# A change to a kernel

A Trainium2 kernel in Tile. Each change is traced through the code before it is run; then its result is given, and at the end why.

## The inputs

From the reference program:

~~~python
D_MODEL = 1024
BATCH = 1
SEQ = 2048
DEPTH = 1
N_Q_HEADS = 16
N_KV_HEADS = 2
HEAD_DIM = 64
Q_GROUP = N_Q_HEADS // N_KV_HEADS
ATTN_WIDTH = N_Q_HEADS * HEAD_DIM
KV_WIDTH = N_KV_HEADS * HEAD_DIM
WINDOW = 128
BLOCK = 128
NEG_INF = -1e30
NUM_BUCKETS = 32
MAX_DISTANCE = 128
POOL_WINDOWS = (2, 4, 8, 16)
N_POOL_GROUPS = 4
POOL_WIDTH = D_MODEL
POOL_GROUP_WIDTH = POOL_WIDTH // N_POOL_GROUPS
DEEPNORM_ALPHA = (2 * DEPTH) ** 0.25
DEEPNORM_BETA = (8 * DEPTH) ** -0.25
LN_EPS = 1e-5
SPLITS = (ATTN_WIDTH, KV_WIDTH, KV_WIDTH, ATTN_WIDTH, POOL_WIDTH, POOL_WIDTH, D_MODEL, D_MODEL)
IN_WIDTH = sum(SPLITS)
kernel_name = "hybrid_swa_sink_pool_deepnorm_adaln"
_drawn_inputs = setup_inputs
def setup_inputs(seed: int = 0) -> dict:
    key = jax.random.key(seed)
    ks = jax.random.split(key, 16)
    f32 = jnp.float32
    n = lambda k, shape: jax.random.normal(k, shape, f32)
    return {
        "x": n(ks[0], (BATCH, SEQ, D_MODEL)),
        "c": n(ks[1], (BATCH, D_MODEL)),
        "rel_bias": 0.5 * n(ks[2], (NUM_BUCKETS, N_Q_HEADS)),
        "w_ada": 0.1 * D_MODEL ** -0.5 * n(ks[3], (DEPTH, D_MODEL, 3 * D_MODEL)),
        "b_ada": 0.01 * n(ks[4], (DEPTH, 3 * D_MODEL)),
        "w_in": D_MODEL ** -0.5 * n(ks[5], (DEPTH, D_MODEL, IN_WIDTH)),
        "sinks": n(ks[6], (DEPTH, N_Q_HEADS)),
        "w_pool_mix": POOL_GROUP_WIDTH ** -0.5 * n(ks[7], (DEPTH, N_POOL_GROUPS, POOL_GROUP_WIDTH, POOL_GROUP_WIDTH)),
        "pool_scale": 1.0 + 0.1 * n(ks[8], (DEPTH, POOL_WIDTH)),
        "w_attn_proj": DEEPNORM_BETA * ATTN_WIDTH ** -0.5 * n(ks[9], (DEPTH, ATTN_WIDTH, D_MODEL)),
        "w_pool_proj": DEEPNORM_BETA * POOL_WIDTH ** -0.5 * n(ks[10], (DEPTH, POOL_WIDTH, D_MODEL)),
        "w_out": DEEPNORM_BETA * D_MODEL ** -0.5 * n(ks[11], (DEPTH, D_MODEL, D_MODEL)),
        "ln_gain": 1.0 + 0.02 * n(ks[12], (DEPTH, D_MODEL)),
        "ln_bias": 0.02 * n(ks[13], (DEPTH, D_MODEL)),
    }
def setup_inputs(seed=0):
    import zlib
    import numpy as np
    out = dict(_drawn_inputs(seed))
    spreads = {}
    factors = {'c': 4.439,
     'rel_bias': 8.0,
     'w_ada': 4.447,
     'b_ada': 8.0,
     'sinks': 8.0,
     'pool_scale': 7.063,
     'w_attn_proj': 3.191,
     'ln_gain': 2.89,
     'ln_bias': 2.747}
    for name, (base, spread) in spreads.items():
        noise = np.random.default_rng([zlib.crc32(name.encode()), seed]).standard_normal(out[name].shape)
        drawn = base * np.exp(spread * noise) if base else spread * noise
        out[name] = __import__('jax').numpy.asarray(drawn.astype(out[name].dtype))
    for name, factor in factors.items():
        out[name] = (out[name] * factor).astype(out[name].dtype)
    return out
~~~

## The kernel

This version passes the check below. Parts that the changes do not touch are left out, as marked.

~~~python
import math
from contextlib import ExitStack
from itertools import cycle
import numpy as np
import concourse.bass as bass
import concourse.tile as tile
from concourse import mybir
from concourse.masks import make_identity
from concourse._compat import with_exitstack
F32 = mybir.dt.float32
F32R = mybir.dt.float32r
AF = mybir.ActivationFunctionType
ALU = mybir.AluOpType
PSUM = bass.MemoryType.PSUM
DRAM = bass.MemoryType.DRAM
P = 128
D = 1024
S = 2048
KT = D // P
CH = 512
NCH = S // CH
NB = CH // P
HEADS = 16
HD = 64
WIN = 128
BUCKETS = 32
MAX_DIST = 128
BIG = 1.0e30
# ... lines 29 to 35 stand in the diff
    dist = np.arange(WIN)
    exact = BUCKETS // 2
    d = np.maximum(dist, 1).astype(np.float32)
    large = exact + (
        np.log(d / np.float32(exact)) / np.float32(math.log(MAX_DIST / exact)) * np.float32(BUCKETS - exact)
    ).astype(np.int32)
    return np.where(dist < exact, dist, np.minimum(large, BUCKETS - 1))
class Ordered:
    def __init__(self, tc, engine):
        self.tc, self.engine = tc, engine
# ... lines 46 to 49 left out
def kernel_body(
    ctx: ExitStack,
    tc: tile.TileContext,
    xt: bass.AP,
    xr: bass.AP,
    c: bass.AP,
    ccol: bass.AP,
    relT: bass.AP,
    wadat: bass.AP,
    wada: bass.AP,
    bada: bass.AP,
    win: bass.AP,
    wpt: bass.AP,
    sinks: bass.AP,
    mix: bass.AP,
    pscale: bass.AP,
    wap: bass.AP,
    wpp: bass.AP,
    wout: bass.AP,
    gain: bass.AP,
    lnb: bass.AP,
    out: bass.AP,
):
    nc = tc.nc
    pe, act, dve, pool, sp = (Ordered(tc, e) for e in (nc.tensor, nc.scalar, nc.vector, nc.gpsimd, nc.sync))
    dp = ctx.enter_context(tc.tile_pool(name="dp", bufs=1, space=DRAM))
    cp = ctx.enter_context(tc.tile_pool(name="cp", bufs=1))
    ps = ctx.enter_context(tc.tile_pool(name="ps", bufs=1, space=PSUM))
    wp = ctx.enter_context(tc.tile_pool(name="wp", bufs=1))
    def set_tile(pl, n):
        return pl.tile([P, 4, 2, CH], F32R, tag=f"set_{n}", name=f"set_{n}")
    sets = {n: set_tile(cp, n) for n in ("B11", "T1", "B21")}
    ident = cp.tile([P, P], F32, name="ident")
    mod = cp.tile([P, 24], F32, name="mod")
    nsink = cp.tile([P, HEADS], F32, name="nsink")
    psc = cp.tile([P, KT], F32, name="psc")
    carry = cp.tile([P, KT, 16], F32, name="carry")
    fix = cp.tile([P, 4, 16], F32, name="fix")
    mhalf = cp.tile([P, 1], F32, name="mhalf")
    own = cp.tile([P, 2, P], mybir.dt.int8, name="own")
    v_last = cp.tile([P, P], F32, name="v_last")
# ... lines 91 to 100 stand in the diff
    set_names = ("B11", "T1", "T2", "B21", "T3", "B22", "T4", "B12")
    def set_store(name):
        return {n: dp.tile([2, P, 2, CH], F32, name=f"{name}_{n}") for n in set_names}
    u1_d = set_store("u1")
    wo_d = set_store("wo")
    ain_d = [set_store(f"ain{s}") for s in range(2)]
    pin_d = [set_store(f"pin{s}") for s in range(2)]
    gates_d = {n: dp.tile([2, KT, 2, P, CH], F32, name=f"{n}_d") for n in ("ag", "pg", "ma", "mp")}
    y_d = dp.tile([2, KT, 2, P, CH], F32, name="y_d")
    def cols(t, n):
        return t[:, n * CH : (n + 1) * CH]
    def as32(ap):
        return ap.bitcast(F32)
    def low(engine, dst, src, hi):
        engine.tensor_tensor(dst, src, as32(hi), ALU.subtract)
    def mm(*args, **kw):
        pe.matmul(*args, **kw)
    def mm3(acc, whi, wlo, uhi, ulo, start, stop, **kw):
        mm(acc, whi, uhi, start=start, stop=False, **kw)
        mm(acc, whi, ulo, start=False, stop=False, **kw)
        mm(acc, wlo, uhi, start=False, stop=stop, **kw)
    def bank(tag="mm"):
        return ps.tile([P, CH], F32, tag=tag, bufs={"mm": 4, "lg": 2, "pt": 1, "pv": 1}[tag], name=tag)
    class Pools:
        def __init__(self, name, **bufs):
            self.name, self.bufs, self.turns = name, bufs, {}
        def __enter__(self):
            self.stack = ExitStack()
            self.t = self.stack.enter_context(tc.tile_pool(name=self.name, bufs=1, reuse_waits="tile"))
# ... lines 130 to 132 left out
        def weights(self):
            return wp.tile([P, 4, CH], F32, tag="W", bufs=2, name="W")
        def last(self, own):
            return (self.t if own else wp).tile([P, CH], F32, tag="A22", bufs=2, name="A22")
        def split(self):
            return wp.tile([P, D], F32R, tag="wset", bufs=4, name="w_set")
        def turn_of(self, ring):
            return next(self.turns[ring]) if ring in self.turns else None
        def spare(self, dt=F32, ring="spare"):
            room = self.turn_of(ring)
            if room is not None:
                return room
            return self.t.tile([P, D], dt, tag="spare", bufs=self.bufs["spare"], name="spare")
        def c(self, name="c", dt=F32, tag="c"):
            return self.t.tile([P, CH], dt, tag=tag, bufs=self.bufs[tag], name=name)
        def p(self, name):
            return self.c(name, tag="p")
    def split_set(name, i, src, n=1, eng=None):
        a, d = eng or (nc.scalar, nc.vector)
        t = sets[name]
        dst = t[:, i : i + n]
        hi, lo = dst[:, :, 0, :], dst[:, :, 1, :]
        if n == 1:
            hi, lo = t[:, i, 0, :], t[:, i, 1, :]
        a.copy(hi, src)
        low(d, lo, src, hi)
    def put(q, store, name, i, src):
        q.dma_start(store[name][i // 2, :, i % 2, :], src)
    def sums_to(ph, store, i, load, work=None, eng=pool):
# ... lines 162 to 169 left out
        def sub(out, a, c):
            return lambda: eng.tensor_tensor(x(*out), x(*a), x(*c), ALU.subtract)
        todo = [(0, fetch)]
        if work:
            todo += [(4, lambda: work(b[0], 0)), (5.5, lambda: work(b[1], 1))]
        made = [("B11", (0, 0)), ("B21", (1, 0)), ("B22", (1, 1))] if work else []
        puts = [(5 + 0.6 * n, *x) for n, x in enumerate(made)]
        at = 7.5 if work else 4
# ... lines 178 to 182 left out
        ):
            todo.append((at, sub(out, a, c)))
            puts.append((at + 2.5, name, out))
            at += 1.5
        for at, name, z in puts:
            todo.append((at, lambda name=name, z=z: put(sp, store, name, i, x(*z))))
        return sorted(todo, key=lambda t: t[0])
# ... lines 190 to 194 left out
    class Quad:
        def __init__(self, srcs, consume, ahead=None):
            self.srcs, self.consume, self.ahead = srcs, consume, ahead
        def load(self, ph, own, q=nc.sync, e=nc.gpsimd):
            self.w, self.a22 = ph.weights(), ph.last(own)
            x = self.w
            if len(self.srcs[0].shape) == 3:
                for dst, src, half in ((x[:, 2, :], 1, 0), (self.a22, 1, 1), (x[:, 0, :], 0, 0), (x[:, 3, :], 0, 1)):
                    q.dma_start(dst.rearrange("p (k q) -> p k q", k=4), self.srcs[src][:, 4 * half : 4 * half + 4, :])
                if e is not None:
# ... lines 205 to 209 left out
            if e is not None:
                self.sum1(e)
        def sum1(self, e):
            e.tensor_tensor(self.w[:, 1, :], self.w[:, 2, :], self.a22, ALU.add)
        def mid(self, e=nc.gpsimd):
            x = self.w
            e.tensor_tensor(x[:, 1, :], x[:, 1, :], x[:, 0, :], ALU.subtract)
            e.tensor_tensor(x[:, 2, :], x[:, 0, :], x[:, 2, :], ALU.subtract)
        def late(self, e=nc.gpsimd):
            x = self.w
            e.tensor_tensor(x[:, 3, :], x[:, 3, :], x[:, 1, :], ALU.subtract)
        def first(self):
# ... lines 222 to 234 left out
    def pair_split(ph, raw, a=nc.scalar, d=nc.vector):
# ... lines 236 to 245 left out
    def product(acc, w, name, first=False, i0=0, i1=4):
        t = sets[name]
        hi, lo = w
        for n, (part, u) in enumerate(((hi, 0), (hi, 1), (lo, 0))):
            for i in range(i0, i1):
                mm(
# ... lines 252 to 256 left out
                    skip_group_check=True,
                )
    def front(ph, q, tick, w=None, then=None):
# ... lines 260 to 340 left out
    def fronts(ph, grp, tick):
        early = []
        first = front(ph, grp[0], tick, None, lambda: early.append(pair_split(ph, grp[1].first())))
        return [first, front(ph, grp[1], tick, early[0])]
    def finish_pairs(ph, grp, opened, tick):
# ... lines 346 to 351 left out
        def begin(x):
# ... lines 353 to 384 left out
    def run_due(every=False):
# ... lines 386 to 389 left out
    def ring(ph, groups, opened, hooks, nxt, after, by_pairs=False):
# ... lines 391 to 412 left out
    def steps(hooks, groups, start, todo):
        sizes = [5 * len(g) + 2 * len(n) for g, n in zip(groups, groups[1:] + [[]])]
        for offset, f in todo:
            gi, at = 0, int(start + offset)
# ... lines 417 to 426 left out
    def set_steps(ph, store):
        todo = []
# ... lines 429 to 436 left out
        for at, (_, name, half) in zip(SPLIT_AT, PLAN):
            todo.append((FETCH_AT[name], lambda n=name, h=half: fetch(n, h)))
            todo.append((at, lambda n=name, h=half: split(n, h)))
        return sorted(todo, key=lambda t: t[0])
    def planned(hooks, ph, store, last, pending={}, groups=()):
        if last:
            pending["steps"] = set_steps(ph, store)
        for p, f in pending["steps"]:
            if (p < 14) == last:
                at = (-1, p) if last else (0, p - 14)
                if p < 0:
                    at = (-2, 14 + p) if len(groups) > 1 else (-1, 0)
# ... lines 449 to 465 left out
    def take_q(m, t, src, a=nc.scalar, d=nc.vector):
# ... lines 467 to 470 left out
        for h in range(2):
            r, o = h * HD, (1 - h) * HD
            d.scalar_tensor_tensor(
                x[o : o + HD, h, :], src[r : r + HD, :], -0.125, as32(x[r : r + HD, h, :]), ALU.mult, ALU.subtract
# ... lines 475 to 481 left out
    def gate_quad(s, name, base, m, kind):
        def consume(ph, mi, t, src):
            g = ph.c("sig")
            if kind:
                nc.scalar.activation(g, src, AF.Silu)
                if kind == "scaled":
                    nc.vector.tensor_scalar(g, g, psc[:, m + mi : m + mi + 1], None, ALU.mult)
            else:
                nc.scalar.copy(g, src)
            defer(2, lambda: sp.dma_start(gates_d[name][s, m + mi, t], g))
        return Quad((win[base + m], win[base + m + 1]), consume)
    def wide(ph, i):
        return ph.t.tile([P, D], F32, tag=f"wide{i}", bufs=1, name=f"wide{i}")
    def gates_ahead(name, s, m, raw):
        g = {}
        def ahead(ph, turn):
            for mi, t in (((0, 0), (1, 1)), ((0, 1), (1, 0)))[turn]:
                x = g[mi, t] = ph.c("g")
                sp.dma_start(x, gates_d[name][s, m + mi, t])
                if raw:
                    wait = {(0, 0): 2, (1, 1): 3, (0, 1): 2, (1, 0): 4}[mi, t]
                    defer(wait, lambda x=x: nc.scalar.activation(x, x, AF.Sigmoid))
        return g, ahead
    unused = []
    def use_up(left=0):
        while len(unused) > left:
            unused.pop(0)()
# ... lines 509 to 513 left out
    def attn_quad(s, m):
        g, ahead = gates_ahead("ma", s, m, True)
        def consume(ph, mi, t, src):
# ... lines 517 to 519 left out
            dve.tensor_tensor(ta[k][:, t * CH : (t + 1) * CH], src, g.pop((mi, t)), ALU.mult)
        return Quad((wap[m], wap[m + 1]), two_behind(consume), ahead)
    def pool_quad(s, m):
        gates, ahead = gates_ahead("mp", s, m, True)
        def consume(ph, mi, t, src):
            g = gates.pop((mi, t))
            dve.tensor_tensor(g, src, g, ALU.mult)
            dst = ta[m + mi][:, t * CH : (t + 1) * CH]
            dve.tensor_tensor(dst, g, dst, ALU.add)
            defer(1, lambda: sp.dma_start(y_d[s, m + mi, t], dst))
# ... lines 530 to 535 left out
    def norm_row(ph, row, z):
        def small(name):
            return ph.t.tile([P, 1], F32, tag=name, bufs=2, name=name)
        total, mean, down, rs = (small(x) for x in ("total", "mean", "down", "rs"))
        def sums():
            act.activation(z, z, AF.Copy, accum_out=total)
        def squares():
            dve.tensor_scalar(mean, total, 1.0 / D, None, ALU.mult)
            dve.tensor_scalar(down, total, -1.0 / D, None, ALU.mult)
            act.activation(ph.spare(), z, AF.Square, bias=down, accum_out=rs)
        def power():
            dve.tensor_scalar(rs, rs, 1.0 / D, EPS, ALU.mult, ALU.add)
            pool.tensor_tensor(rs, rs, mhalf, ALU.pow)
            dve.scalar_tensor_tensor(z, z, mean, vec["gain"], ALU.subtract, ALU.mult)
        def scale():
            dve.scalar_tensor_tensor(z, z, rs, vec["lnb"], ALU.mult, ALU.add)
# ... lines 552 to 554 left out
        if row < 12:
            for at, f in ((1, sums), (2, squares), (3, power), (4, scale), (6, store)):
                defer(at, f)
            return
        sums()
        for at, f in ((1, squares), (2, power), (3, scale), (3, store)):
            defer(at, f)
    def last_stats(row, n, zn):
        nc.vector.bn_stats(carry[:, row - 12, 6 * n : 6 * n + 6], zn)
    def last_norm(row, z):
        st, mv, rs = (carry[:, row - 12, a:b] for a, b in ((0, 12), (12, 14), (14, 15)))
        nc.vector.bn_aggr(mv, st)
        nc.vector.tensor_scalar(rs, mv[:, 1:2], EPS, None, ALU.add)
        nc.gpsimd.tensor_tensor(rs, rs, mhalf, ALU.pow)
        nc.vector.scalar_tensor_tensor(z, z, mv[:, 0:1], vec["gain"], ALU.subtract, ALU.mult)
# ... lines 570 to 572 left out
        for row, z, rs in ending[::-1]:
            for n, q in enumerate((nc.sync, nc.scalar)):
                zn = cols(z, n)
                nc.vector.scalar_tensor_tensor(zn, zn, rs, cols(vec["lnb"], n), ALU.mult, ALU.add)
# ... lines 577 to 580 left out
    def out_quad(k):
        def consume(ph, mi, n, src):
# ... lines 583 to 586 left out
            nc.vector.scalar_tensor_tensor(zn, zn, ALPHA, src, ALU.mult, ALU.add)
# ... lines 588 to 590 left out
                if row > 13:
                    last_norm(row, z)
                else:
                    norm_row(ph, row, z)
        return Quad(tuple(y_row(k + i) for i in range(2)), consume)
    def turn_v(ph, s, t, vt):
        nonlocal dv
        if t == 0:
            dv = kvp.tile([P, 2 * NB, P], F32R, tag="dv", name="dv")
        vtp = bank(("pt", "pv")[t]).rearrange("p (b a d) -> p b a d", b=NB, a=2)
# ... lines 601 to 623 stand in the diff
            rows = slice(kv * HD, kv * HD + HD)
            dst = kvp.tile([P, 2, CH], F32R, tag="dv", name="k1") if kv else kk[:, :, c0 : c0 + CH]
            for half in (kv, 1 - kv):
                to = slice(half * HD, half * HD + HD)
                nc.scalar.copy(dst[to, 0, :], kp[rows, :])
                low(nc.vector, dst[to, 1, :], kp[rows, :], dst[rows, 0, :])
            if kv:
                sp.dma_start(k_d[s, :, :, c0 : c0 + CH], as32(dst))
            elif s == 0 and t == 1:
                sp.dma_start(k_end_d, as32(dst[:, :, CH - P :]))
# ... lines 634 to 644 stand in the diff
            if len(ds) == 0:
                continue
            t0, t1 = WIN - 1 - int(ds[-1]), WIN - int(ds[0])
            assert t1 - t0 == len(ds)
            for a in range(2):
                pool.tensor_scalar(
                    et[:, a, t0:t1], rel[:, b : b + 1].to_broadcast([HEADS, t1 - t0]), -1.0, None, ALU.mult
                )
        pool.dma_start(e_d, room[0:HEADS, D : D + ET])
    def spread_bias(j):
        act.dma_start(e_rep[:, 2 * j : 2 * j + 2, :], e_d[2 * j : 2 * j + 2, :].partition_broadcast(P))
    def attention(ph, s, fills, post, opened):
        tp = ph.t
        run_due(True)
        quads = [q for _, _, q in fills] + post
        K = len(fills)
        def ld(name, src, bufs):
            x = tp.tile([P, CH], F32, tag=name, bufs=bufs, name=name)
# ... lines 663 to 686 stand in the diff
            for x in ready:
                x[2]()
        def pool_sums(m, t, acc):
            g = m // 2
            w = POOL_W[g]
            vb = tp.tile([P, 16 + CH], F32, tag="vb", bufs=2, name="vb")
            act.copy(vb[:, 16:], acc)
            act.copy(vb[:, 0:16], carry[:, m, :])
            act.copy(carry[:, m, :], acc[:, CH - 16 :])
            cur, k, c0 = vb, 1, 16
            while k < w:
                last = 2 * k == w
                lo_t = 16 - (w - 2 * k)
                if last:
                    nx = tp.tile([P, CH], F32, tag="fin", bufs=2, name="fin")
                    dst = nx
                else:
                    nx = tp.tile([P, 16 + CH], F32, tag=f"nxt{k % 3}", bufs=1, name="nxt")
                    dst = nx[:, lo_t:]
                pool.tensor_tensor(dst, cur[:, lo_t:], cur[:, lo_t - k : 16 + CH - k], ALU.add)
                cur, k = nx, 2 * k
            if s == 0 and t == 0:
                pool.tensor_tensor(cur[:, 0:16], cur[:, 0:16], fix[:, g, :], ALU.mult)
            return cur, vb[:, 16:]
        pool_free, free_b = [-9, -9], [0]
        def keep_raw(store, m, t, x):
            put(sp, store, (("B11", "B12"), ("B21", "B22"))[m % 2][t], m // 2, x)
        def take_p(m, t, acc):
            n = max(now_n[0], pool_free[1] + 1, pool_free[0] + 3)
            pool_free[:] = pool_free[1], n
            wait = 1 if POOL_W[m // 2] < 8 else 2
# ... lines 718 to 727 stand in the diff
                pool.tensor_tensor(p, p, pg, ALU.mult)
                later(n + wait + 1, lambda: keep_raw(pin_d[s], m, t, p))
            later(n + wait, second)
            if own:
                free_b[0] = n
            if n == now_n[0]:
                first()
            else:
                later(n, first)
        def take_gate(name, m, t, src, kept):
            x = src
            if not kept:
                x = tp.tile([P, CH], F32, tag="raw", bufs=1, name="raw")
                act.copy(x, src)
            later(now_n[0], lambda: sp.dma_start(gates_d[name][s, m, t], x))
        def take(x, mi, t, src, kept=False):
# ... lines 744 to 746 left out
            elif kind == "q":
                n = 8 * (m - 2 + mi) + NB * t + NB - 1
                if kept and n > now_n[0]:
                    later(n, lambda: take_q(m + mi, t, src, act, dve))
# ... lines 751 to 764 left out
        for x, (kind, m, _) in enumerate(fills):
            if kind == "mix" and POOL_W[m // 2] >= 8:
                on_dve |= {(x, "T3"), (x, "T4"), (x + 1, "T2"), (x + 1, "T3")}
        def split(i):
# ... lines 769 to 774 left out
            act.copy(hi, q.block(name))
            low(dve if name == "T1" or (x, name) in on_dve else pool, lo, q.block(name), hi)
            if name == "T1":
                q.mid(pool)
            elif name == "B21":
                q.late(pool)
        def begun(i):
            x, name = seq[i]
            if name == "T1":
                st[x][1] = bank()
                if x < K:
                    later(free_b[0], lambda: seed(x))
                    if free_b[0] < now_n[0]:
                        run_coming()
            if name == "B11":
                st[x] = [bank(), None, None, None]
# ... lines 791 to 796 left out
        def seed(x):
            st[x][2] = bank()
            act.copy(st[x][2], st[x][0])
        def ended(i):
# ... lines 801 to 804 left out
            if name == "T1":
                p5 = st[x][3] = tp.tile([P, CH], F32, tag="p5", bufs=2, name="p5")
                act.copy(p5, b)
            elif name == "B21":
                take(x, 0, 0, a)
            elif name == "B22":
                take(x, 0, 1, b)
            elif name == "T4":
# ... lines 813 to 815 left out
        def close():
            while closing:
                x, name = closing.pop()
                _, b, c, p5 = st[x]
                dve.tensor_tensor(b if name == "T2" else p5, c, p5, ALU.add)
        def filling():
            for i, (x, name) in enumerate(seq):
# ... lines 823 to 825 left out
                w = made.pop(i)
# ... lines 827 to 833 left out
        def score_mms(j, b, q, x):
            k0 = P if s == 0 and b == 0 else 0
            lg = bank("lg").rearrange("p (h k) -> p h k", h=2)
            for h in range(2):
                for hl in range(2):
                    mm(
                        lg[:, h, k0:],
                        x[:, h, q * P : (q + 1) * P],
                        kk[:, hl, b * P + k0 : (b + 2) * P],
                        start=hl == 0,
# ... lines 844 to 860 stand in the diff
        bts = {0: bias_tile(0)}
        for i in (-3, -2):
            for j in splits.get(i, ()):
                split(j)
        seed(0)
        act.activation(warm, mhalf, AF.Exp)
        p5 = st[0][3] = tp.tile([P, CH], F32, tag="p5", bufs=2, name="p5")
        act.copy(p5, st[0][1])
        for j in splits.get(-1, ()):
            split(j)
        def sums_between(n0, i):
            for offset, f in [(0, rooms), *sums_to(ph, ain_d[s], i, load_raw(ain_d[s], i), eng=dve)]:
                later(n0 + math.ceil(offset / 2), f)
        def rooms():
            ph.turns["spare"] = iter([kvp.tile([P, D], F32, tag=f"qs0{t}", name=f"room{t}") for t in range(2)])
# ... lines 876 to 882 stand in the diff
            j, t, b = n // U, n // NB % 2, n % NB
# ... lines 884 to 926 stand in the diff
                    dve.tensor_tensor_reduce(
                        L[:, h, 0:P],
                        both[:, h],
                        bt[:, h],
                        1.0,
                        nsink[:, 2 * j + h : 2 * j + h + 1],
                        ALU.add,
                        ALU.min,
                        nm[:, h : h + 1],
                    )
                    act.activation(
                        L[:, h, 0 : P + 1],
                        L[:, h, 0 : P + 1],
# ... lines 940 to 983 stand in the diff
        run_coming(True)
        result = []
        for x, q in enumerate(post):
            result.append([*st[K + x][:2], None, pair_split(ph, q.second())[::-1]])
            q.late()
        return result
    make_identity(nc, ident)
    nc.gpsimd.memset(own, 1)
    nc.gpsimd.affine_select(
        out=own, in_=own, compare_op=ALU.is_ge, fill=0.0, base=0, pattern=[[0, 2], [-1, P]], channel_multiplier=1
# ... lines 994 to 997 left out
    for g, w in enumerate(POOL_W):
# ... lines 999 to 1002 left out
    def fold_parts(ph, g):
# ... lines 1004 to 1010 left out
        def split(half):
            if half == 0:
                for n in ("mhi", "mlo"):
                    m.append(ph.t.tile([P, CH], F32R, tag="mix", bufs=2, name=n))
                act.copy(m[0], r[0])
                low(dve, m[1], r[0], m[0])
            w[:] = rooms["fold"]
            act.copy(w[0], r[1 + half])
            low(dve, w[1], r[1 + half], w[0])
        accs = []
        def fold(half):
            mhi, mlo = m
            hi, lo = w
            for i in range(0, 4, 2):
                acc = bank("pt" if i else "pv").rearrange("p (e c) -> p e c", e=2)
                accs.append((4 * half + i, acc))
                for e in range(2):
                    for ct in range(2):
                        a0 = ct * CH + (i + e) * P
                        cols = slice(ct * 256, (ct + 1) * 256)
                        mm3(acc[:, e], hi[:, a0 : a0 + P], lo[:, a0 : a0 + P], mhi[:, cols], mlo[:, cols], ct == 0, ct == 1)
        def keep():
            for k, acc in accs:
                st = ph.c("st").rearrange("p (m e d) -> p m e d", m=2, e=2)
                act.copy(st.rearrange("p m e d -> p e m d"), acc.rearrange("p e (m d) -> p e m d", m=2))
                dst = wmix_d[2 * g : 2 * g + 2, :, k : k + 2, :].rearrange("m p k d -> p m k d")
                sp.dma_start(dst, st)
# ... lines 1038 to 1047 left out
    def modulate(u, k):
        act.activation(u, u, AF.Identity, bias=mod[:, k : k + 1], scale=mod[:, KT + k : KT + k + 1])
    def gate_quads(s):
        kv, turn = kv_quad(s)
        g = {}
        for name, base, kind in (("ag", TAG, "silu"), ("pg", TPG, "scaled"), ("ma", TMA, "raw"), ("mp", TMP, "raw")):
            for m in range(0, KT, 2):
                g[name, m] = gate_quad(s, name, base, m, "" if (name, m) in (("mp", 4), ("mp", 6)) else kind)
        def row(name, *ms):
            return [g[name, m] for m in ms]
        ring_groups = [row("ag", 0, 2), row("ag", 4, 6), row("pg", 0, 2), [kv, q_quad(0)], row("pg", 4, 6)]
        x = {n: [mk(m) for m in range(0, KT, 2)] for n, mk in (("mix", mix_quad), ("q", q_quad))}
# ... lines 1060 to 1066 left out
    def gate_modulation(ph, m, cb):
# ... lines 1068 to 1071 left out
        def work():
            dve.tensor_tensor_reduce(
                wa[0], wa[0], cb, 1.0, mod[:, m : m + 1], ALU.mult, ALU.add, mod[:, m : m + 1]
            )
        return (0, fetch), (3, work)
    def head(ph, plan0):
        ct = ph.t.tile([P, KT], F32, tag="ct", bufs=1, name="ct")
        sg = ph.t.tile([P, KT], F32, tag="sg", bufs=1, name="sg")
        cb = ph.t.tile([P, D], F32, tag="cb", bufs=1, name="cb")
        kq, kk_room, vv_room = rooms_of("head")
        early = [cp.tile([P, 4 * D], F32, tag=f"set_{n}", name=f"head_{n}") for n in ("B22", "T3", "T4")]
        places = [t[:, i * D : (i + 1) * D] for t in early for i in range(4)] + kq
# ... lines 1084 to 1086 left out
        sp.dma_start(cb, c.partition_broadcast(P))
        act.dma_start(mod, bada)
        act.dma_start(psc, pscale)
        act.dma_start(nsink, sinks.partition_broadcast(P))
# ... lines 1091 to 1094 left out
        dve.tensor_scalar(mod[:, KT:], mod[:, KT:], 1.0, None, ALU.add)
        xs, ts, sums, starts = {}, {}, {}, []
        def load(k):
            for w, m in zip(ws[k], (k, KT + k)):
                sp.dma_start(w, (wadat if m < KT else wada)[m])
# ... lines 1100 to 1106 left out
            else:
                xs[k] = [cols(vv_room, 0) if k == 5 else ph.c("x"), ph.last(True)]
            for h, x in enumerate(xs[k]):
# ... lines 1110 to 1125 left out
        def parts(name, i, src):
            split_set(name, i, src, eng=(act, dve))
# ... lines 1128 to 1132 left out
        def t1_parts(k):
            hi, lo = sets["T1"][:, k, 0, :], sets["T1"][:, k, 1, :]
            scale = mod[:, KT + k : KT + k + 1]
# ... lines 1136 to 1153 left out
        def begin(x):
# ... lines 1155 to 1260 left out
        dve.tensor_tensor(opened[0][1], opened[0][2], opened[0][4], ALU.add)
# ... lines 1262 to 1265 left out
        for i in range(4):
            parts("T3", i, xs[i][0])
        opened[0].append(pair_split(ph, grp[0].third(), act, dve)[::-1])
        def rest_b22():
            for i in range(4):
                parts("B22", i, xs[4 + i][1])
        def rest_t4():
            dve.tensor_scalar(nsink, nsink, -1.0, None, ALU.mult)
            for i in range(4):
                minus(xs[4 + i][0], xs[4 + i][0], ts[i])
            for i in range(4):
                parts("T4", i, xs[4 + i][0])
        return opened, cb, [rest_b22, rest_t4]
    def turned(hooks, turn, gi):
        for i in range(2):
            hooks.setdefault((gi, 1 + 2 * i), []).append(lambda i=i: turn(i))
    def first_phase(ph, plan0, opened, cb, rest):
        groups, fills, _, turn = plan0
        hooks = {}
        def at(group, pos, f):
            hooks.setdefault((group, pos), []).append(f)
        for g in range(4):
            steps(hooks, groups, (9, 17, 25, 33)[g], fold_parts(ph, g))
        turned(hooks, lambda i: turn(ph, i), 4)
        for j in range(KT):
            at(j // 2, 3 + 5 * (j % 2), lambda j=j: spread_bias(j))
        for i in range(4):
            ks = (i, 4 + i)
            todo = sums_to(
# ... lines 1295 to 1300 left out
            steps(hooks, groups, (5, 18, 31, 47)[i], todo)
        for i in range(8):
            steps(hooks, groups, 6 + 4 * i, gate_modulation(ph, 2 * KT + i, cb))
        at(3, 0, lambda: ph.turns.clear())
        at(0, 4, lambda: groups[0][1].late(dve))
        for n, f in zip((4, 6), rest):
            at(0, n, f)
        opened_by = [q for _, _, q in fills[:2]]
        return ring(ph, groups, opened, hooks, opened_by, lambda tick: [front(ph, opened_by[0], tick)])
    def second_phase(ph, opened, post, plan1):
        groups, fills, _, turn = plan1
        cb = ph.t.tile([P, D], F32, tag="cb", bufs=1, name="cb")
        hooks = {}
        def gate_rows():
            nc.scalar.dma_start(gate_d.rearrange("k p -> p k"), mod[:, 16:24], allow_slow_non_contiguous=True)
            nc.scalar.dma_start(cb, gate_d.rearrange("k p -> (k p)").partition_broadcast(P))
# ... lines 1317 to 1320 left out
        for raw, i in ((ain_d[0], 3), *((pin_d[0], i) for i in range(4))):
            side.append(sums_to(ph, raw, i, load_raw(raw, i)))
        for i in range(4):
            ks = (i, 4 + i)
            side.append(sums_to(
# ... lines 1326 to 1329 left out
                lambda x, r: dve.tensor_tensor(x, x, cb, ALU.mult),
            ))
        ahead, hooks = hooks, {}
        for start, todo in zip((14, 18, 22, 26, 30, 33, 36, 43, 48), side):
            for offset, f in todo:
                at = int(start + offset) - 14
                hooks.setdefault((at // 14, at % 14), []).append(f)
# ... lines 1337 to 1341 left out
        planned(hooks, ph, None, False)
        hooks.setdefault((2, 0), []).append(lambda: ph.turns.clear())
        turned(hooks, lambda i: turn(ph, i), 4)
        opened_by = [q for _, _, q in fills[:2]]
        return ring(ph, groups, opened, hooks, opened_by, lambda tick: [front(ph, opened_by[0], tick)])
    def pairs(make):
        return [[make(m), make(m + 2)] for m in (0, 4)]
    rooms = {}
    kk = vv = dv = None
# ... lines 1351 to 1363 stand in the diff
        return t[:, n * D : (n + 1) * D]
    kv_stack = ExitStack()
    kvp = kv_stack.enter_context(tc.tile_pool(name="kvp", bufs=1))
    def late_sets(pl, *names):
        for n in names:
            sets[n] = set_tile(pl, n)
    plans = [gate_quads(s) for s in range(2)]
    with Pools("g0", spare=2, p=2, c=5) as ph:
        started = head(ph, plans[0])
        kq, k, v = rooms_of("first", F32R)
# ... lines 1374 to 1376 left out
        ph.turns["spare"] = cycle([None, None, *(as32(x) for x in kq[2:])])
# ... lines 1378 to 1388 left out
    with Pools("mix", spare=4, p=2, c=8) as ph:
        for k in range(4, KT):
            ta[k] = wide(ph, k)
        phases = [([plans[1][2]], None)]
        for s in range(2):
            phases.append((pairs(lambda m, s=s: attn_quad(s, m)), ain_d[s]))
            phases.append((pairs(lambda m, s=s: pool_quad(s, m)), pin_d[s]))
        outs = [out_quad(k) for k in range(0, S // P, 2)]
        phases.append(([outs[i : i + 2] for i in range(0, 8, 2)], wo_d))
        every = [(i, gi) for i, (groups, _) in enumerate(phases) for gi in range(len(groups))]
        sides = [{} for _ in phases]
        for n, (raw, i) in enumerate([(ain_d[1], 3), *((pin_d[1], i) for i in range(4))]):
            for offset, f in sums_to(ph, raw, i, load_raw(raw, i)):
                at = int(11 + 14 * n + offset)
                i, gi = every[at // 14]
                sides[i].setdefault((gi, at % 14), []).append(f)
        for i, (groups, store) in enumerate(phases):
# ... lines 1406 to 1413 left out
            else:
                def vectors():
                    for name, src in (("gain", gain), ("lnb", lnb)):
                        vec[name] = wide(ph, len(vec))
                        sp.dma_start(vec[name], src.partition_broadcast(P))
                hooks.setdefault((0, 3), []).append(vectors)
                for at, row in ((1, 2), (1, 3), (5, 4), (5, 5)):
                    hooks.setdefault((0, at), []).append(lambda row=row: load_z(ph, row))
# ... lines 1422 to 1427 left out
_OUT = (S, D)
def kernel(**inputs):
# ... lines 1430 to 1435 left out
    def m_tiles(w, order=range(KT)):
        return w.reshape(KT, P, -1, P)[list(order)].transpose(2, 1, 0, 3).reshape(-1, P, D)
    by_halves = (0, 2, 4, 6, 1, 3, 5, 7)
    pin = 2 * D + 2 * P
    laid = {
        "xt": x.reshape(2, 2, CH, KT, P).transpose(0, 3, 4, 1, 2).reshape(2, KT, P, 2 * CH),
        "xr": x,
        "c": a["c"][0],
        "ccol": a["c"][0].reshape(KT, P).T,
        "relT": a["rel_bias"].T,
        "wadat": m_tiles(a["w_ada"][0][:, : 8 * P]),
        "wada": a["w_ada"][0].T.reshape(24, P, D),
        "bada": a["b_ada"][0].reshape(24, P).T,
        "win": np.concatenate([m_tiles(wi[:, :pin]), m_tiles(wi[:, pin + D :])]),
        "wpt": wi[:, pin : pin + D].T.reshape(4, 2, P, 2, CH).transpose(0, 3, 2, 1, 4).reshape(4, 2, P, D),
        "sinks": a["sinks"][0],
        "mix": a["w_pool_mix"][0].reshape(4, 2, P, 256).transpose(0, 2, 1, 3).reshape(4, P, 512),
        "pscale": a["pool_scale"][0].reshape(KT, P).T,
        "wap": m_tiles(a["w_attn_proj"][0], by_halves),
        "wpp": m_tiles(a["w_pool_proj"][0], by_halves),
        "wout": a["w_out"][0].reshape(KT, P, 2, CH).transpose(0, 2, 1, 3),
# ... lines 1457 to 1461 left out
    for name in _INS:
        v = np.ascontiguousarray(laid[name])
        arrays[f"in_{name}_dram"] = v
        args.append(nc.dram_tensor(f"in_{name}_dram", v.shape, mybir.dt.from_np(v.dtype), kind="ExternalInput").ap())
    args.append(nc.dram_tensor("out_0_dram", _OUT, F32, kind="ExternalOutput").ap())
# ... lines 1467 to 1469 left out
    return r.results[0]["out_0_dram"].reshape(1, S, D)
~~~

## The check

Each version is built for the chip and then run in the instruction-level simulator with its race detector on. The run must end, and the outputs must be finite and agree with the reference within bounds. A version can fail by a data race, a semaphore race, a deadlock, NaN or inf, wrong values, a read of memory that it has not written, or a refusal by the build. The simulator fills memory that was never written with NaN and refuses most reads of bytes that still belong to an earlier tile. Tile gives a tile its slot at its first write; tiles of one tag take their slots in the order in which the code first writes them, while other ready work may be reordered; a deadlock over slots is found when the kernel is built.

## Change 1, to the kernel above

~~~diff
--- before.py
+++ after.py
@@ -29,7 +29,7 @@
 ALPHA = 2.0 ** 0.25
 EPS = 1e-5
 POOL_W = (2, 4, 8, 16)
-ET = 256
+ET = 384
 WIDE = 64
 TQ, TK, TV, TAG, TPG, TMA, TMP = 0, 8, 9, 10, 18, 26, 34
 def buckets():
@@ -91,10 +91,10 @@
     warm = cp.tile([P, 1], F32, name="warm")
     wmix_d = dp.tile([KT, P, KT, P], F32, name="wmix_d")
     k_d = dp.tile([2, P, 2, P + 2 * CH], F32, name="k_d")
-    v_d = dp.tile([2, P, 2 * NB + 1, P], F32, name="v_d")
+    v_d = dp.tile([2, P, 2 * NB, P], F32, name="v_d")
     dv_d = dp.tile([2, P, 2 * NB, P], F32, name="dv_d")
+    r_d = dp.tile([2, 2 * KT, 2 * NB, P], F32, name="r_d")
     k_end_d = dp.tile([P, 2, P], F32, name="k_end_d")
-    v_end_d = dp.tile([P, P], F32, name="v_end_d")
     e_d = dp.tile([HEADS, ET], F32, name="e_d")
     e_rep = dp.tile([P, HEADS, ET], F32, name="e_rep")
     gate_d = dp.tile([KT, P], F32, name="gate_d")
@@ -601,23 +601,19 @@
         for b in range(NB):
             pe.transpose(vtp[:, b].rearrange("p a d -> p (a d)"), vt[:, b * P : (b + 1) * P], ident)
         last = v_last.rearrange("p (a d) -> p a d", a=2)
-        whole, steps = (ph.c(x).rearrange("p (b a d) -> p b a d", b=NB, a=2) for x in ("vw", "vs"))
-        nc.scalar.copy(whole, vtp)
-        nc.gpsimd.tensor_tensor(steps[:, 1:], whole[:, 1:], whole[:, 0 : NB - 1], ALU.subtract)
-        nc.gpsimd.tensor_tensor(steps[:, 0], whole[:, 0], last, ALU.subtract)
-        nc.scalar.copy(last, whole[:, NB - 1])
-        def parts(dst, src):
-            nc.scalar.copy(dst[:, :, 0:HD], src)
-            low(nc.vector, dst[:, :, HD:], src, dst[:, :, 0:HD])
-        for full, src, stored, first in ((vv, vtp, v_d, 1), (dv, steps, dv_d, 0)):
-            blocks = slice(first + NB * t, first + NB * (t + 1))
+        front_of, steps = (ph.c(x).rearrange("p (b a d) -> p b a d", b=NB, a=2) for x in ("vf", "vs"))
+        nc.scalar.copy(front_of[:, 1:], vtp[:, 0 : NB - 1])
+        nc.scalar.copy(front_of[:, 0], last)
+        nc.scalar.copy(last, vtp[:, NB - 1])
+        nc.vector.tensor_tensor(steps, vtp, front_of, ALU.subtract)
+        blocks = slice(NB * t, NB * (t + 1))
+        for full, src, stored in ((vv, front_of, v_d), (dv, steps, dv_d)):
             for kv in range(2):
                 dst = ph.c("v1", F32R).rearrange("p (b d) -> p b d", b=NB) if kv else full[:, blocks]
-                parts(dst, src[:, :, kv, :])
+                nc.scalar.copy(dst[:, :, 0:HD], src[:, :, kv, :])
+                low(nc.vector, dst[:, :, HD:], src[:, :, kv, :], dst[:, :, 0:HD])
                 if kv:
                     sp.dma_start(stored[s, :, blocks], as32(dst))
-                elif s == 0 and t == 1 and first:
-                    sp.dma_start(v_end_d, as32(dst[:, NB - 1]))
     def take_k(ph, s, t, kp):
         c0 = P + t * CH
         for kv in range(2):
@@ -634,11 +630,11 @@
     def load_kv(s):
         if s:
             sp.dma_start(as32(kk[:, :, 0:P]), k_end_d)
-            sp.dma_start(as32(vv[:, 0]), v_end_d)
     def bias_rows():
         room = cp.tile([P, 4 * D], F32, tag="set_T2", name="head_T2")
-        rel, et = room[0:HEADS, 0:BUCKETS], room[0:HEADS, D : D + ET].rearrange("h (a t) -> h a t", a=2)
+        rel, et = room[0:HEADS, 0:BUCKETS], room[0:HEADS, D : D + ET].rearrange("h (a t) -> h a t", a=3)
         act.dma_start(rel, relT)
+        pool.memset(et[:, 2], BIG)
         bk = buckets()
         for b in range(BUCKETS):
             ds = np.nonzero(bk == b)[0]
@@ -663,24 +659,20 @@
             sp.dma_start(x, src)
             return x
         def bias_tile(j):
-            bt = tp.tile([P, 2, P], F32, tag="bt", bufs=2, name="bt")
             e_src = e_rep[:, 2 * j : 2 * j + 2, :]
-            sp.dma_start(bt, bass.AP(e_src.tensor, e_src.offset + P - 1, [[HEADS * ET - 1, P], [ET, 2], [1, P]]))
-            return bt
-        def own_half(out, x, fill, blocks, turned):
-            pool.affine_select(
-                out=out,
-                in_=x,
-                compare_op=ALU.is_ge,
-                fill=fill,
-                base=0,
-                pattern=[[0, 2]] * blocks + [[turned, P]],
-                channel_multiplier=-turned,
-            )
+            def ld_bias(tag, bufs, start):
+                x = tp.tile([P, 2, P], F32, tag=tag, bufs=bufs, name=tag)
+                at = e_src.offset + start + P - 1
+                sp.dma_start(x, bass.AP(e_src.tensor, at, [[HEADS * ET - 1, P], [ET, 2], [1, P]]))
+                return x
+            return ld_bias("bt", 2, 0), None if s else ld_bias("b0", 1, P)
         now_n, coming = [0], []
         def later(n, f):
             coming.append((max(n, now_n[0]), len(coming), f))
         def run_coming(every=False):
+            while coming and every:
+                coming.sort(key=lambda x: x[:2])
+                coming.pop(0)[2]()
             ready = sorted((x for x in coming if every or x[0] <= now_n[0]), key=lambda x: x[:2])
             for x in ready:
                 coming.remove(x)
@@ -718,10 +710,10 @@
             own = (m % 2, t) == (0, 1)
             x = []
             def first():
-                x.append(ld("pg", gates_d["pg"][s, m, t], 2))
                 x.extend(pool_sums(m, t, acc))
+                later(n + wait - 1, lambda: x.append(ld("pg", gates_d["pg"][s, m, t], 1)))
             def second():
-                pg, p, copied = x
+                p, copied, pg = x
                 dve.scalar_tensor_tensor(
                     p, p, 1.0 / POOL_W[m // 2], copied if own else acc, ALU.mult, ALU.subtract
                 )
@@ -844,17 +836,26 @@
                         stop=hl == 1,
                     )
             return lg, k0
-        def turn_mms(L):
-            pt = ps.tile([P, 2, P], F32, tag="pt", bufs=1, name="pt")
-            for h in range(2):
-                pe.transpose(pt[:, h, :], L[:, h, 0:P], ident)
+        def turn_mms(pair):
+            pt = ps.tile([P, 2, 2, P], F32, tag="pt", bufs=1, name="pt")
+            for i, L in enumerate(pair):
+                for h in range(2):
+                    pe.transpose(pt[:, i, h, :], L[:, h, 0:P], ident)
             return pt
-        def value_mms(b, px, pm):
-            pv = bank("pv")[:, 0 : 2 * P].rearrange("p (h q) -> p h q", h=2)
-            todo = [(x[:, u], m[:, b]) for x, m in ((px, dv if pm is None else vv), (pm, dv)) if x is not None for u in range(2)]
-            for n, (x, m) in enumerate(todo):
-                mm(pv, m, x, start=n == 0, stop=n == len(todo) - 1)
-            return pv
+        def value_mms(pv, u, px, v, begin):
+            for i in range(2):
+                b = (u + i) % U
+                if begin and s == 0 and b == 0:
+                    continue
+                for x in range(2):
+                    mm(
+                        pv[:, i],
+                        v[:, b],
+                        px[:, x, i],
+                        start=begin and x == 0 and (i == 0 or (s == 0 and b == 1)),
+                        stop=not begin and i == 1 and x == 1,
+                        skip_group_check=True,
+                    )
         N = KT * 2 * NB
         U = 2 * NB
         load_kv(s)
@@ -876,7 +877,27 @@
         for i, n0 in enumerate((39, 55, 61)):
             sums_between(n0, i)
         fill = filling()
-        lgs, exps, Ls, pvs, outs, ags = {}, {}, {}, {}, {}, {}
+        lgs, Ls, pvs, outs, Rs = {}, {}, {}, {}, {}
+        sums = tp.tile([P, 2 * KT, 2, NB], F32, tag="sums", bufs=1, name="sums")
+        nc.vector.memset(sums, 1.0)
+        rows = tp.tile([P, P], F32, tag="rows", bufs=1, name="rows")
+        def spread_sums(x):
+            rt = ps.tile([P, P], F32, tag="pt", bufs=1, name="rt")
+            pe.transpose(rt, sums.rearrange("p x h b -> p (x h b)"), ident)
+            r = x // 4 * 32
+            act.copy(rows[r : r + 32], rt[r : r + 32])
+            sp.dma_start(r_d[s, x], rows[8 * x : 8 * x + 8])
+            R = tp.tile([P, CH], F32, tag="ag", bufs=1, name="R")
+            for h in range(2):
+                src = r_d[s, x, h * NB : (h + 1) * NB].rearrange("b q -> (b q)")
+                sp.dma_start(R[h * HD : (h + 1) * HD], src.partition_broadcast(HD))
+            return R
+        def close_out(x, o, R):
+            dve.tensor_tensor(o, o, R, ALU.mult)
+            ag = ld("ag", gates_d["ag"][s, x // 2, x % 2], 1)
+            n = now_n[0]
+            later(n + 1, lambda: pool.tensor_tensor(o, o, ag, ALU.mult))
+            later(n + 2, lambda: keep_raw(ain_d[s], x // 2, x % 2, o))
         total, done = 4 * len(seq), 0
         for n in range(N + 3):
             now_n[0] = n
@@ -884,43 +905,24 @@
             if n < N:
                 lgs[n] = score_mms(j, n % U, b, qs[j, t])
             pt = None
-            if n - 2 in Ls:
-                L, k0 = Ls.pop(n - 2)
-                pt = turn_mms(L)
-            if n - 1 in exps:
-                sm = exps[n - 1][2]
-                dve.reciprocal(sm, sm)
+            if n % 2 == 0 and n - 2 in Ls:
+                pt = turn_mms([Ls.pop(n - 2), Ls.pop(n - 1)])
+            if n % NB == 0 and n:
+                dve.reciprocal(sums[:, n // NB - 1], sums[:, n // NB - 1])
+            if n % NB == 1 and n > NB:
+                Rs[n // NB - 1] = spread_sums(n // NB - 1)
             close()
-            if n - 3 in pvs:
-                pv = pvs.pop(n - 3)
-                jj, tt, bb = (n - 3) // U, (n - 3) // NB % 2, (n - 3) % NB
-                if bb == 0:
-                    outs[jj, tt] = tp.tile([P, CH], F32, tag="o", bufs=2, name="o")
-                if bb == 1:
-                    ags[jj, tt] = ld("ag", gates_d["ag"][s, jj, tt], 1)
-                o2 = tp.tile([HD, 2, P], F32, tag="o2", bufs=1, name="o2")
-                act.copy(o2, pv[HD:])
-                for h in range(2):
-                    dve.tensor_tensor(
-                        outs[jj, tt][h * HD : (h + 1) * HD, bb * P : (bb + 1) * P], pv[0:HD, h, :], o2[:, h, :], ALU.add
-                    )
-            if n - 1 in exps:
-                E, e0, sm = exps[n - 1]
-                act.activation(E[:, 0, 0:P], E[:, 0, 0:P], AF.Copy, scale=sm[:, 0:1])
             if pt is not None:
-                px = tp.tile([P, 2, 2, P], F32R, tag="px", bufs=1, name="px")
+                px = tp.tile([P, 2, 2, 2, P], F32R, tag="px", bufs=1, name="px")
                 act.copy(px[:, 0], pt)
             if n < N:
                 lg, c0 = lgs.pop(n)
                 L = tp.tile([P, 2, P + 4], F32, tag="L", bufs=3, name="L")
                 nm = tp.tile([P, 2], F32, tag="nm", bufs=4, name="nm")
-                sm = tp.tile([P, 2], F32, tag="sm", bufs=4, name="sm")
                 act.copy(L[:, :, P], nsink[:, 2 * j : 2 * j + 2])
-                both, bt = lg[:, :, 0:P], bts[j]
+                (bt, b0), both = bts[j], lg[:, :, 0:P]
                 if c0:
-                    both = lg[:, :, P:]
-                    bt = tp.tile([P, 2, P], F32, tag="pm", bufs=1, name="b0")
-                    own_half(bt, bts[j], BIG, 1, -1)
+                    bt, both = b0, lg[:, :, P:]
                 else:
                     dve.copy_predicated(both, own, lg[:, :, P:])
                 for h in range(2):
@@ -940,44 +942,48 @@
                         AF.Exp,
                         bias=nm[:, h : h + 1],
                         scale=-1.0,
-                        accum_out=sm[:, h : h + 1],
+                        accum_out=sums[:, n // NB, h, b : b + 1],
                     )
-                exps[n] = (L, c0, sm)
+                Ls[n] = L
             if pt is not None:
                 low(dve, px[:, 1], pt, px[:, 0])
-                pm = None
-                if not k0:
-                    pm = tp.tile([P, 2, 2, P], F32R, tag="pm", bufs=1, name="pm")
-                    own_half(pm, px, 0.0, 2, 1)
-            if n - 1 in exps:
-                E, e0, sm = exps.pop(n - 1)
-                dve.tensor_scalar(E[:, 1, 0:P], E[:, 1, 0:P], sm[:, 1:2], None, ALU.mult)
-                Ls[n - 1] = (E, e0)
+            if n % 2 == 0 and n - 4 in pvs:
+                pv = pvs.pop(n - 4)
+                x, bb = (n - 4) // NB, (n - 4) % NB
+                if bb == 0:
+                    outs[x] = tp.tile([P, CH], F32, tag="o", bufs=2, name="o")
+                o2 = tp.tile([HD, 2, 2, P], F32, tag="o2", bufs=1, name="o2")
+                act.copy(o2, pv[HD:])
+                for h in range(2):
+                    o = outs[x][h * HD : (h + 1) * HD, bb * P : (bb + 2) * P].rearrange("p (b q) -> p b q", b=2)
+                    dve.tensor_tensor(o, pv[0:HD, :, h, :], o2[:, :, h, :], ALU.add)
+                if bb:
+                    later(n + 1, lambda x=x: close_out(x, outs.pop(x), Rs.pop(x)))
             while done < -(-total * (n + 1) // (N + 3)):
                 next(fill)
                 done += 1
             if pt is not None:
-                pvs[n - 2] = value_mms((n - 2) % U, px, pm)
+                pv = pvs[n - 2] = bank("pv").rearrange("p (i h q) -> p i h q", i=2, h=2)
+                value_mms(pv, n - 2, px, vv, True)
+                pool.affine_select(
+                    out=px, in_=px, compare_op=ALU.is_ge, fill=0.0, base=0, pattern=[[0, 8], [1, P]], channel_multiplier=-1
+                )
+            elif n - 3 in pvs:
+                value_mms(pvs[n - 3], n - 3, px, dv, False)
             run_coming()
             if n % U == 2 and j + 1 < KT:
                 bts[j + 1] = bias_tile(j + 1)
-            for x in [x for x in outs if n == x[0] * U + x[1] * NB + NB + 2]:
-                o = outs.pop(x)
-                pool.tensor_tensor(o, o, ags.pop(x), ALU.mult)
-                later(n + 1, lambda x=x, o=o: keep_raw(ain_d[s], *x, o))
             if n == 28:
                 if s:
                     sp.dma_start(as32(kk[:, :, 0:P]), k_d[0, :, :, 2 * CH :])
                 sp.dma_start(as32(kk[:, :, P : P + CH]), k_d[s, :, :, P : P + CH])
             if n == 30:
-                if s:
-                    sp.dma_start(as32(vv[:, 0]), v_d[0, :, 2 * NB])
-                sp.dma_start(as32(vv[:, 1 : 1 + NB]), v_d[s, :, 1 : 1 + NB])
+                sp.dma_start(as32(vv[:, 0:NB]), v_d[s, :, 0:NB])
                 sp.dma_start(as32(dv[:, 0:NB]), dv_d[s, :, 0:NB])
             if n == 31:
                 sp.dma_start(as32(kk[:, :, P + CH :]), k_d[s, :, :, P + CH :])
             if n == 33:
-                sp.dma_start(as32(vv[:, 1 + NB :]), v_d[s, :, 1 + NB :])
+                sp.dma_start(as32(vv[:, NB:]), v_d[s, :, NB:])
                 sp.dma_start(as32(dv[:, NB:]), dv_d[s, :, NB:])
         for _ in fill:
             pass
@@ -1351,13 +1357,13 @@
     def rooms_of(name, dt=F32):
         q = [kvp.tile([P, D], dt, tag=f"qs{i // 2}{i % 2}", name=f"{name}_qs{i}") for i in range(4)]
         k = kvp.tile([P, 2 * (P + 2 * CH)], F32, tag="kk", name=f"{name}_kk")
-        v = kvp.tile([P, (2 * NB + 1) * P], F32, tag="vv", name=f"{name}_vv")
+        v = kvp.tile([P, 2 * NB * P], F32, tag="vv", name=f"{name}_vv")
         return q, k, v
     def place_kv(ph):
         nonlocal kk, vv
         ph.turns.clear()
         kk = kvp.tile([P, 2, P + 2 * CH], F32R, tag="kk", name="kk")
-        vv = kvp.tile([P, 2 * NB + 1, P], F32R, tag="vv", name="vv")
+        vv = kvp.tile([P, 2 * NB, P], F32R, tag="vv", name="vv")
     def qs_tile(mi, t):
         return kvp.tile([P, 2, CH], F32R, tag=f"qs{mi}{t}", name=f"qs{mi}{t}")
     def cols2(t, n):
~~~

### Trace

1. Hunks in order.
- `ET` 256→384: `e_d`, `e_rep`, `et`.
- DRAM: `v_d` loses a block, `v_end_d` goes, `r_d` [2,16,8,128] is new.
- `turn_v`: `vv` now holds `front_of` (the previous block's V), `dv` holds `steps`.
- `load_kv`/`bias_rows`: no V preload; `et` gains a BIG third.
- `bias_tile` returns (bt, b0); `own_half` goes; `run_coming(True)` drains.
- `take_p`: `pg` loaded later, bufs 2→1.
- `turn_mms`/`value_mms` work on pairs of blocks; banks `pt`, `pv`.
- Loop: `sums`, `rows`, `R`, `close_out`; late normalisation.
- Reloads and rooms: `vv` has 8 blocks.

2. Bias indices. Partition p, key k reads row p at `start + 127 - p + k`. For start 0, k ≤ p lands at 0..127, where t = 127-d gives d = p-k. For k > p it lands in 128..254, giving d = 128+p-k. For start 128, k ≤ p falls in a=1 (d = p-k) and k > p falls in 256..382, which `pool.memset(et[:, 2], BIG)` wrote. The signs match: logits are negated, so +BIG gives exp 0. `b0` has one slot; it is read at n%8=0 and the next is written at n%8=2.

3. `turn_v`. `front_of[:, 1:]` takes blocks 0..2 of `vtp`, `front_of[:, 0]` takes `last`, and then `last` takes block 3. `steps = vtp - front_of` has one PSUM input, which VectorE allows. Is `v_last` set before the first turn? The removed line `whole[:, 0] - last` read it as well, and block 0 of `dv` alone gave block 0's result, so it has to start at zero; its memset is among the lines left out. For s=1, `last` is block 7 of s=0, so `vv[:, 0]` no longer needs the preload.

4. Algebra. Output of block b is E·V(b-1) over all keys plus the k ≤ q part of E times (V(b)-V(b-1)). In `px` the partition is the key; `pattern=[[0, 8], [1, P]], channel_multiplier=-1` keeps q-k ≥ 0. 8·128 = 1024 is the free size of [2,2,2,128], contiguous. The lines do not show how the builder matches a two-dim pattern to that view; counts agree. The dtype and engine are those of the removed mask; it is now in place, after the PE reads that Tile orders before it.

5. Pair loop. n=2: `Ls` 0 and 1 are transposed into one 2 KiB bank; `px` is filled, `value_mms(begin)` runs, then the mask. n=3: `n - 3 in pvs` is true for key 0 and the `dv` half runs with the same `px`. n=4: key 0 is evacuated before `bank("pv")` is taken again; the new `px` comes after the n=3 reads. Middle n=32: pair 30,31 uses blocks 6,7. Last: n=64 takes 62,63, n=65 adds `dv`, n=66 evacuates; the range ends at 66. `L` needs three slots and has three.

6. Do the PSUM bits work with two outputs in one bank? Normally only i=0, x=0 has `start`. As the Trainium skill's PSUM page states, that clears bits over the whole bank in all written quadrants, so i=1 first overwrites and then adds. For s=0, u%8=0, i=0 is skipped and i=1 (b=1) starts, again clearing the bank; the later `dv` write at i=0 finds clear bits and overwrites. No second start comes between the halves. Both combinations come out right.

7. Sums. Each `accum_out` fills one column of `sums[:, n//4, h, b]`. At n=4 group 0 is inverted, after the n=3 exps. At n=5 `spread_sums(0)` transposes all 128 columns; untouched ones hold 1.0 from the memset. Partition of rt is 8x+4h+b. x=5: r=32, rows 32..63 are copied and 40..47 are stored; the 32-partition starts are legal. R puts h at partitions 64h and b·128+q on the free axis, the layout of `o`. The last group: inverted at 64, spread at 65. `rt` takes the `pt` slot between the reads of n=4 and the transpose of n=6.

8. Slot `ag`, bufs 1, serves R and ag. R(x) is written at 4x+5; `close_out` at 4x+7 multiplies and then loads ag; pool reads it at 4x+8; R(x+1) comes at 4x+9. Creation order equals use order. For x=15 `close_out` is queued for 67, after the loop. `run_coming(True)` pops sorted entries one by one, so the two entries that `close_out` adds also run. A single snapshot would have lost them; the new while loop closes this.

9. `pg` with one slot. The list order is now p, copied, pg, matching the unpacking. Is the load always before `second`? Its key is n+wait-1 against n+wait. When `first` is itself deferred, the load waits for the next `run_coming`, where its smaller key sorts first. With equal waits, load B can share a turn with second A, and `len(coming)` does not fix which is issued first. If B is issued first, its DMA waits for pool A, whose `pg` was loaded a turn earlier; nothing visible in A's chain needs a later sp entry. A wait-2 tile directly followed by a wait-1 tile could swap the loads and lock up; both halves of a quad share one window, and the order of mix quads is in lines left out. A remaining doubt, not a finding.

10. Reloads. n=30 overwrites `vv`/`dv` blocks 0..3; the last `dv` use of block 3 was at n=29. n=33 overwrites 4..7 after the same turn's `value_mms(pvs[30], …, dv)`. The new head first reads any of blocks 0..3 at n=34. Writes to `v_d` and reads use the same 0..7 indices.

11. Evacuation and space. `o2` [64,2,2,128] and `pv[0:HD, :, h, :]` agree; one PSUM input. `o` (two slots): group x is stored at 4x+9, and x+2 first writes at 4x+12. SBUF per partition: px +2048, o2 +1024, b0 +1024, sums and rows +1024, against pm -2048, pg -2048, vv -512 and sm -128: about +0.4 KiB. The total cannot be formed. The head's room shrinks to exactly D columns; visible use is `cols(vv_room, 0)`.

12. Weighing. No certain fault was met. The riskiest new access is the shared `pv` bank with one start, closed by the start expression and the bank-wide clear. Remaining doubts are the tight SBUF, the mask's view, and `pg` order across quads. The forecast is that the version passes.

Verdict before the run: it passes the check (chance of passing: 77 in 100).

### Result

The version passed the check.

## Why change 1 passed

A near version deadlocked:

~~~text
DeadlockException: Deadlock detected!
Tile fin_4292 (needed by I-4293, InstTensorTensor from kernel.py::48) is waiting for a slot of tag 'fin' (without tag= or offset=, a tile's tag is its name) of pool 'a0' (bufs=2); all of that tag's slots are held by fin_4097, fin_4209.
Tile pg_4282 (needed by I-4283, InstDMACopy from kernel.py::48) is waiting for a slot of tag 'pg' (without tag= or offset=, a tile's tag is its name) of pool 'a0' (bufs=1); all of that tag's slots are held by pg_4199.
If the tiles on a line above must be live at the same time, raise bufs= for their tag or give some of them another tag.
  line 1473, in kernel: with _tile.TileContext(nc) as tc:
~~~

From that version to this one:

~~~diff
--- before.py
+++ after.py
@@ -711,8 +711,8 @@
             x = []
             def first():
-                x.append(ld("pg", gates_d["pg"][s, m, t], 1))
                 x.extend(pool_sums(m, t, acc))
+                later(n + wait - 1, lambda: x.append(ld("pg", gates_d["pg"][s, m, t], 1)))
             def second():
-                pg, p, copied = x
+                p, copied, pg = x
                 dve.scalar_tensor_tensor(
                     p, p, 1.0 / POOL_W[m // 2], copied if own else acc, ALU.mult, ALU.subtract
~~~

The one-slot `pg` load was the likeliest break. `later(n + wait - 1, ...)` keeps it right.

In the near version `first()` issued that load before `pool_sums`. `pool_free` gives takes at, say, turns 0, 1 and 3 (A, B, C; wait 2). C's `first()` runs at once inside `fill`, ahead of that turn's `run_coming()`. A's `keep_raw` (0+2+1) and B's `second` (1+2) are both due in turn 3, so both are issued after C's load.

The message fits, with likely roles: pg_4199 and fin_4209 are B's, fin_4097 is A's, pg_4282 and fin_4292 are C's. I-4283 on `sp` waits for B's multiply by `pg`, which follows I-4293 on `pool`. I-4293 waits for fin_4097, freed by A's store on `sp` behind I-4283. `Ordered` queues close the cycle. The message names the tiles and slots; that this pair of queues closes it is read from the order of the calls, since the body of `Ordered` is left out.

Now C's load falls in turn 3+2-1 = 4, after A's store and B's `second`. The rule, from code and message: a load waiting for a slot must not precede, on its queue, work that the freeing of that slot depends on. The near version stopped in the build, so nothing reached a chip.

The trace in hindsight. Step 9 decided it, in part: it tested the moved `pg` load and found that a shared turn is harmless because "nothing visible in A's chain needs a later sp entry". It did not name the `fin` link: the `pool` queue waits on a `keep_raw` store. With spacing 3 that store (turn at most 1, for takes at -2, 0, 1 and wait 2) precedes the load in turn 2, so the claim holds. No step on which the verdict rests is false. Step 5 overstates one count: `turn_mms` reads the two held `L` tiles before the turn's new one is written, so two slots would do and the third only spares a wait. Steps 3, 9 and 11 leaned on left-out lines: the first value of `v_last`, the order of mix quads, the space total. The pass settles these doubts and the mask's view for this build and simulator only.

To carry over. When a load tag drops to one slot, follow the slot's last reader through its engine queue to every other slot wait there, and check that no release of those sits behind the load on the load's own queue.
